# The finish of the second block's depthwise convolution for its fourth channel chunk: GpSimd's share of the taps, its signal to VectorE, and where VectorE joins the partial sums

A Trainium2 kernel in raw Bass, reviewed for correctness before it was run.

## The reference

~~~python
import jax, jax.numpy as jnp
from jax import lax
import numpy as np
D_MODEL = 1024
BATCH = 1
SEQ = 256
DEPTH = 2
CHUNK = 64
D_MIX = D_MODEL
POOL_WINDOWS = (2, 4, 8, 16)
N_POOL_GROUPS = len(POOL_WINDOWS)
D_POOL = D_MIX // 4
POOL_GC = D_POOL // N_POOL_GROUPS
D_SGU = D_MIX // 2
SGU_HEADS = 4
SGU_HD = D_SGU // SGU_HEADS
SGU_BLOCK = 128
D_CONV = D_MIX - D_POOL - D_SGU
CONV_W = 3
D_IN = D_POOL + 2 * D_SGU + 3 * D_CONV
SPLITS = (D_POOL, D_POOL + D_SGU, D_POOL + 2 * D_SGU, D_POOL + 2 * D_SGU + D_CONV, D_POOL + 2 * D_SGU + 2 * D_CONV)
D_FF = (7 * D_MODEL) // 2
N_EXPERTS = 8
TOP_K = 2
N_DENSE = (DEPTH + 1) // 2
N_MOE = DEPTH // 2
EPS = 1e-6
def rmsnorm(x, g):
    xf = x.astype(jnp.float32)
    y = xf * lax.rsqrt(jnp.mean(xf * xf, axis=-1, keepdims=True) + EPS)
    return (y * g.astype(jnp.float32)).astype(x.dtype)
def layernorm(x, g, b):
    xf = x.astype(jnp.float32)
    mu = jnp.mean(xf, axis=-1, keepdims=True)
    var = jnp.mean(jnp.square(xf - mu), axis=-1, keepdims=True)
    y = (xf - mu) * lax.rsqrt(var + EPS)
    return (y * g.astype(jnp.float32) + b.astype(jnp.float32)).astype(x.dtype)
def swiglu(h, w_gate, w_up, w_down):
    return (jax.nn.silu(h @ w_gate) * (h @ w_up)) @ w_down
def pool_mixer(a, pool_w, pool_scale):
    bsz, seq, _ = a.shape
    af = a.astype(jnp.float32).reshape(bsz, seq, N_POOL_GROUPS, POOL_GC)
    cs = jnp.cumsum(af, axis=1)
    pos = jnp.arange(seq)
    outs = []
    for g, w in enumerate(POOL_WINDOWS):
        c = cs[:, :, g]
        c_prev = jnp.pad(c, ((0, 0), (w, 0), (0, 0)))[:, :seq]
        count = jnp.minimum(pos + 1, w).astype(jnp.float32)[None, :, None]
        outs.append((c - c_prev) / count - af[:, :, g])
    d = jnp.stack(outs, axis=2).astype(a.dtype)
    y = jnp.einsum("bsgc,gcd->bsgd", d, pool_w)
    return y.reshape(bsz, seq, D_POOL) * pool_scale
def sgu_mixer(u, v, ln_g, ln_b, w_s, b_s):
    bsz, seq, _ = u.shape
    n_blk = seq // SGU_BLOCK
    vn = layernorm(v, ln_g, ln_b).reshape(bsz, n_blk, SGU_BLOCK, SGU_HEADS, SGU_HD)
    cid = jnp.arange(SGU_BLOCK) // CHUNK
    mask = (cid[:, None] >= cid[None, :]).astype(w_s.dtype)
    mixed = jnp.einsum("hij,bnjhc->bnihc", w_s * mask, vn) + b_s.T[None, None, :, :, None]
    return u * mixed.reshape(bsz, seq, D_SGU)
def short_conv_mixer(gb, gc, xc, conv_w):
    z = gc * xc
    zc = lax.conv_general_dilated(
        z, conv_w[:, None, :], window_strides=(1,), padding=[(CONV_W - 1, 0)],
        dimension_numbers=("NWC", "WIO", "NWC"), feature_group_count=D_CONV)
    return gb * zc
def token_mixer(h, w_in, pool_w, pool_scale, sgu_ln_g, sgu_ln_b, sgu_w, sgu_b, conv_w, group_g, w_out):
    p = h @ w_in
    a, u, v, gb, gc, xc = jnp.split(p, list(SPLITS), axis=-1)
    y_a = pool_mixer(a, pool_w, pool_scale)
    y_b = sgu_mixer(u, v, sgu_ln_g, sgu_ln_b, sgu_w, sgu_b)
    y_c = short_conv_mixer(gb, gc, xc, conv_w)
    y = jnp.concatenate([
        rmsnorm(y_a, group_g[:D_POOL]),
        rmsnorm(y_b, group_g[D_POOL:D_POOL + D_SGU]),
        rmsnorm(y_c, group_g[D_POOL + D_SGU:]),
    ], axis=-1)
    return y @ w_out
def moe_ffn(h, router_w, router_b, w_gate, w_up, w_down):
    bsz, seq, d = h.shape
    t = h.reshape(bsz * seq, d)
    logits = t.astype(jnp.float32) @ router_w.astype(jnp.float32) + router_b.astype(jnp.float32)
    top_v, top_i = lax.top_k(logits, TOP_K)
    gates = jax.nn.softmax(top_v, axis=-1)
    combine = jnp.sum(jax.nn.one_hot(top_i, N_EXPERTS, dtype=jnp.float32) * gates[..., None], axis=1)
    out = jnp.zeros((bsz * seq, d), jnp.float32)
    for e in range(N_EXPERTS):
        y_e = swiglu(t, w_gate[e], w_up[e], w_down[e])
        out = out + combine[:, e:e + 1] * y_e.astype(jnp.float32)
    return out.astype(h.dtype).reshape(bsz, seq, d)
def first_inputs(seed: int = 0) -> dict:
    key = jax.random.key(seed)
    ks = jax.random.split(key, 24)
    def nrm(k, shape, scale):
        return jax.random.normal(k, shape, jnp.float32) * scale
    return {
        "x": nrm(ks[0], (BATCH, SEQ, D_MODEL), 1.0),
        "norm1_g": 1.0 + nrm(ks[1], (DEPTH, D_MODEL), 0.05),
        "w_in": nrm(ks[2], (DEPTH, D_MODEL, D_IN), D_MODEL ** -0.5),
        "pool_w": nrm(ks[3], (DEPTH, N_POOL_GROUPS, POOL_GC, POOL_GC), POOL_GC ** -0.5),
        "pool_scale": 1.0 + nrm(ks[4], (DEPTH, D_POOL), 0.1),
        "sgu_ln_g": 1.0 + nrm(ks[5], (DEPTH, D_SGU), 0.05),
        "sgu_ln_b": nrm(ks[6], (DEPTH, D_SGU), 0.02),
        "sgu_w": nrm(ks[7], (DEPTH, SGU_HEADS, SGU_BLOCK, SGU_BLOCK), SGU_BLOCK ** -0.5),
        "sgu_b": 1.0 + nrm(ks[8], (DEPTH, SGU_HEADS, SGU_BLOCK), 0.05),
        "conv_w": nrm(ks[9], (DEPTH, CONV_W, D_CONV), CONV_W ** -0.5),
        "group_g": 1.0 + nrm(ks[10], (DEPTH, D_MIX), 0.05),
        "w_out": nrm(ks[11], (DEPTH, D_MIX, D_MODEL), D_MIX ** -0.5),
        "norm2_g": 1.0 + nrm(ks[12], (DEPTH, D_MODEL), 0.05),
        "ffn_w_gate": nrm(ks[13], (N_DENSE, D_MODEL, D_FF), D_MODEL ** -0.5),
        "ffn_w_up": nrm(ks[14], (N_DENSE, D_MODEL, D_FF), D_MODEL ** -0.5),
        "ffn_w_down": nrm(ks[15], (N_DENSE, D_FF, D_MODEL), D_FF ** -0.5),
        "router_w": nrm(ks[16], (N_MOE, D_MODEL, N_EXPERTS), D_MODEL ** -0.5),
        "router_b": nrm(ks[17], (N_MOE, N_EXPERTS), 0.01),
        "moe_w_gate": nrm(ks[18], (N_MOE, N_EXPERTS, D_MODEL, D_FF), D_MODEL ** -0.5),
        "moe_w_up": nrm(ks[19], (N_MOE, N_EXPERTS, D_MODEL, D_FF), D_MODEL ** -0.5),
        "moe_w_down": nrm(ks[20], (N_MOE, N_EXPERTS, D_FF, D_MODEL), D_FF ** -0.5),
        "final_g": 1.0 + nrm(ks[21], (D_MODEL,), 0.05),
    }
def first_block(x, norm1_g, w_in, pool_w, pool_scale, sgu_ln_g, sgu_ln_b, sgu_w, sgu_b, conv_w,
              group_g, w_out, norm2_g, ffn_w_gate, ffn_w_up, ffn_w_down, router_w, router_b,
              moe_w_gate, moe_w_up, moe_w_down, final_g):
    for l in range(DEPTH):
        h = rmsnorm(x, norm1_g[l])
        x = x + token_mixer(h, w_in[l], pool_w[l], pool_scale[l], sgu_ln_g[l], sgu_ln_b[l],
                            sgu_w[l], sgu_b[l], conv_w[l], group_g[l], w_out[l])
        h = rmsnorm(x, norm2_g[l])
        j = l // 2
        if l % 2 == 0:
            x = x + swiglu(h, ffn_w_gate[j], ffn_w_up[j], ffn_w_down[j])
        else:
            x = x + moe_ffn(h, router_w[j], router_b[j], moe_w_gate[j], moe_w_up[j], moe_w_down[j])
    return rmsnorm(x, final_g)
Q_BLOCK = 128
D_MIX_2 = D_MODEL
N_HEADS = 8
QK_NOPE = 64
QK_ROPE = 32
QK_DIM = QK_NOPE + QK_ROPE
V_DIM = 64
Q_LORA = 384
KV_LORA = 256
ATTN_W = N_HEADS * V_DIM
CONV_W_2 = D_MIX_2 - ATTN_W
CONV_K = 31
D_FF_2 = 2816
ROPE_THETA = 10000.0
IN_COLS = Q_LORA + KV_LORA + QK_ROPE + 2 * CONV_W_2
def rms_norm(x, g):
    xf = x.astype(jnp.float32)
    y = xf * lax.rsqrt(jnp.mean(xf * xf, axis=-1, keepdims=True) + EPS)
    return (y * g.astype(jnp.float32)).astype(x.dtype)
def layer_norm(x, g, b):
    xf = x.astype(jnp.float32)
    mu = jnp.mean(xf, axis=-1, keepdims=True)
    xc = xf - mu
    y = xc * lax.rsqrt(jnp.mean(xc * xc, axis=-1, keepdims=True) + EPS)
    return (y * g.astype(jnp.float32) + b.astype(jnp.float32)).astype(x.dtype)
def swiglu_2(x, w_gate, w_up, w_down):
    return (jax.nn.silu(x @ w_gate) * (x @ w_up)) @ w_down
def rope_tables(seq_len):
    pos = jnp.arange(seq_len, dtype=jnp.float32)
    inv_freq = 1.0 / (ROPE_THETA ** (jnp.arange(0, QK_ROPE, 2, dtype=jnp.float32) / QK_ROPE))
    ang = pos[:, None] * inv_freq[None, :]
    return jnp.cos(ang), jnp.sin(ang)
def apply_rope(x, cos, sin):
    xf = x.astype(jnp.float32)
    half = QK_ROPE // 2
    x1, x2 = xf[..., :half], xf[..., half:]
    c, s = cos[None, :, None, :], sin[None, :, None, :]
    out = jnp.concatenate([x1 * c - x2 * s, x1 * s + x2 * c], axis=-1)
    return out.astype(x.dtype)
def chunk_causal_attention(q, k, v):
    b, h, s, _ = q.shape
    scale = QK_DIM ** -0.5
    outs = []
    for i in range(s // Q_BLOCK):
        q0 = i * Q_BLOCK
        k_end = q0 + Q_BLOCK
        qs = q[:, :, q0:k_end]
        ks = k[:, :, :k_end]
        vs = v[:, :, :k_end]
        scores = jnp.einsum('bhqd,bhkd->bhqk', qs, ks).astype(jnp.float32) * scale
        q_chunk = (q0 + jnp.arange(Q_BLOCK)) // CHUNK
        k_chunk = jnp.arange(k_end) // CHUNK
        allowed = k_chunk[None, :] <= q_chunk[:, None]
        scores = jnp.where(allowed[None, None], scores, -1e30)
        probs = jax.nn.softmax(scores, axis=-1).astype(vs.dtype)
        outs.append(jnp.einsum('bhqk,bhkd->bqhd', probs, vs))
    out = jnp.concatenate(outs, axis=1)
    return out.reshape(b, s, h * V_DIM)
def mla_group(c_q_raw, c_kv_raw, k_pe_raw, q_lat_g, w_uq, kv_lat_g, w_ukv, q_g, k_g, cos, sin):
    b, s, _ = c_q_raw.shape
    q = (rms_norm(c_q_raw, q_lat_g) @ w_uq).reshape(b, s, N_HEADS, QK_DIM)
    kv = (rms_norm(c_kv_raw, kv_lat_g) @ w_ukv).reshape(b, s, N_HEADS, QK_NOPE + V_DIM)
    k_nope, v = kv[..., :QK_NOPE], kv[..., QK_NOPE:]
    k_pe = jnp.broadcast_to(k_pe_raw[:, :, None, :], (b, s, N_HEADS, QK_ROPE))
    k = jnp.concatenate([k_nope, k_pe], axis=-1)
    q = rms_norm(q, q_g)
    k = rms_norm(k, k_g)
    q = jnp.concatenate([q[..., :QK_NOPE], apply_rope(q[..., QK_NOPE:], cos, sin)], axis=-1)
    k = jnp.concatenate([k[..., :QK_NOPE], apply_rope(k[..., QK_NOPE:], cos, sin)], axis=-1)
    q = jnp.transpose(q, (0, 2, 1, 3))
    k = jnp.transpose(k, (0, 2, 1, 3))
    v = jnp.transpose(v, (0, 2, 1, 3))
    return chunk_causal_attention(q, k, v)
def conv_group(u_raw, conv_w, conv_b, ln_g, ln_b):
    a, g = u_raw[..., :CONV_W_2], u_raw[..., CONV_W_2:]
    u = a * jax.nn.sigmoid(g)
    y = lax.conv_general_dilated(
        u, conv_w[:, None, :].astype(u.dtype),
        window_strides=(1,), padding=[(CONV_K - 1, 0)],
        dimension_numbers=('NWC', 'WIO', 'NWC'),
        feature_group_count=CONV_W_2)
    y = y + conv_b
    return jax.nn.silu(layer_norm(y, ln_g, ln_b))
def second_inputs(seed: int = 0) -> dict:
    key = jax.random.key(seed)
    ks = jax.random.split(key, 24)
    L, D, F = DEPTH, D_MODEL, D_FF_2
    def w(k, shape, fan_in):
        return jax.random.normal(k, shape, jnp.float32) * (fan_in ** -0.5)
    def gain(k, shape):
        return 1.0 + 0.02 * jax.random.normal(k, shape, jnp.float32)
    def bias(k, shape):
        return 0.02 * jax.random.normal(k, shape, jnp.float32)
    return {
        "x": jax.random.normal(ks[0], (BATCH, SEQ, D), jnp.float32),
        "ffn1_norm": gain(ks[1], (L, D)),
        "ffn1_w_gate": w(ks[2], (L, D, F), D),
        "ffn1_w_up": w(ks[3], (L, D, F), D),
        "ffn1_w_down": w(ks[4], (L, F, D), F),
        "mix_norm": gain(ks[5], (L, D)),
        "w_in": w(ks[6], (L, D, IN_COLS), D),
        "q_latent_norm": gain(ks[7], (L, Q_LORA)),
        "w_uq": w(ks[8], (L, Q_LORA, N_HEADS * QK_DIM), Q_LORA),
        "kv_latent_norm": gain(ks[9], (L, KV_LORA)),
        "w_ukv": w(ks[10], (L, KV_LORA, N_HEADS * (QK_NOPE + V_DIM)), KV_LORA),
        "q_norm": gain(ks[11], (L, QK_DIM)),
        "k_norm": gain(ks[12], (L, QK_DIM)),
        "conv_w": w(ks[13], (L, CONV_K, CONV_W_2), CONV_K),
        "conv_b": bias(ks[14], (L, CONV_W_2)),
        "conv_ln_g": gain(ks[15], (L, CONV_W_2)),
        "conv_ln_b": bias(ks[16], (L, CONV_W_2)),
        "w_out": w(ks[17], (L, D_MIX_2, D), D_MIX_2),
        "ffn2_norm": gain(ks[18], (L, D)),
        "ffn2_w_gate": w(ks[19], (L, D, F), D),
        "ffn2_w_up": w(ks[20], (L, D, F), D),
        "ffn2_w_down": w(ks[21], (L, F, D), F),
        "post_norm": gain(ks[22], (L, D)),
    }
def second_block(x, ffn1_norm, ffn1_w_gate, ffn1_w_up, ffn1_w_down, mix_norm, w_in,
              q_latent_norm, w_uq, kv_latent_norm, w_ukv, q_norm, k_norm,
              conv_w, conv_b, conv_ln_g, conv_ln_b, w_out,
              ffn2_norm, ffn2_w_gate, ffn2_w_up, ffn2_w_down, post_norm):
    cos, sin = rope_tables(x.shape[1])
    o_kv = Q_LORA
    o_pe = Q_LORA + KV_LORA
    o_cv = Q_LORA + KV_LORA + QK_ROPE
    for l in range(DEPTH):
        x = x + 0.5 * swiglu_2(rms_norm(x, ffn1_norm[l]), ffn1_w_gate[l], ffn1_w_up[l], ffn1_w_down[l])
        h = rms_norm(x, mix_norm[l])
        p = h @ w_in[l]
        attn = mla_group(p[..., :o_kv], p[..., o_kv:o_pe], p[..., o_pe:o_cv],
                         q_latent_norm[l], w_uq[l], kv_latent_norm[l], w_ukv[l],
                         q_norm[l], k_norm[l], cos, sin)
        conv = conv_group(p[..., o_cv:], conv_w[l], conv_b[l], conv_ln_g[l], conv_ln_b[l])
        x = x + jnp.concatenate([attn, conv], axis=-1) @ w_out[l]
        x = x + 0.5 * swiglu_2(rms_norm(x, ffn2_norm[l]), ffn2_w_gate[l], ffn2_w_up[l], ffn2_w_down[l])
        x = rms_norm(x, post_norm[l])
    return x
def setup_inputs(seed=0):
    out = dict(first_inputs(seed))
    for name, value in second_inputs(seed + 1).items():
        if name != "x":
            out[name + "_2"] = value
    return out
def reference(
    x, norm1_g, w_in, pool_w, pool_scale, sgu_ln_g, sgu_ln_b, sgu_w, sgu_b, conv_w, group_g,
    w_out, norm2_g, ffn_w_gate, ffn_w_up, ffn_w_down, router_w, router_b, moe_w_gate, moe_w_up,
    moe_w_down, final_g, ffn1_norm_2, ffn1_w_gate_2, ffn1_w_up_2, ffn1_w_down_2, mix_norm_2,
    w_in_2, q_latent_norm_2, w_uq_2, kv_latent_norm_2, w_ukv_2, q_norm_2, k_norm_2, conv_w_2,
    conv_b_2, conv_ln_g_2, conv_ln_b_2, w_out_2, ffn2_norm_2, ffn2_w_gate_2, ffn2_w_up_2,
    ffn2_w_down_2, post_norm_2,
):
    x = first_block(
        x, norm1_g, w_in, pool_w, pool_scale, sgu_ln_g, sgu_ln_b, sgu_w, sgu_b, conv_w, group_g,
        w_out, norm2_g, ffn_w_gate, ffn_w_up, ffn_w_down, router_w, router_b, moe_w_gate,
        moe_w_up, moe_w_down, final_g,
    )
    return second_block(
        x, ffn1_norm_2, ffn1_w_gate_2, ffn1_w_up_2, ffn1_w_down_2, mix_norm_2, w_in_2,
        q_latent_norm_2, w_uq_2, kv_latent_norm_2, w_ukv_2, q_norm_2, k_norm_2, conv_w_2,
        conv_b_2, conv_ln_g_2, conv_ln_b_2, w_out_2, ffn2_norm_2, ffn2_w_gate_2, ffn2_w_up_2,
        ffn2_w_down_2, post_norm_2,
    )
_drawn_inputs = setup_inputs
def setup_inputs(seed=0):
    import zlib
    import numpy as np
    out = dict(_drawn_inputs(seed))
    spreads = {}
    factors = {'sgu_ln_b': 2.846,
     'router_b': 3.614,
     'ffn1_norm_2': 4.349,
     'mix_norm_2': 4.208,
     'q_latent_norm_2': 8.0,
     'kv_latent_norm_2': 8.0,
     'q_norm_2': 8.0,
     'k_norm_2': 8.0,
     'conv_ln_g_2': 4.111,
     'conv_ln_b_2': 4.411,
     'ffn2_norm_2': 5.109}
    for name, (base, spread) in spreads.items():
        noise = np.random.default_rng([zlib.crc32(name.encode()), seed]).standard_normal(out[name].shape)
        drawn = base * np.exp(spread * noise) if base else spread * noise
        out[name] = __import__('jax').numpy.asarray(drawn.astype(out[name].dtype))
    for name, factor in factors.items():
        out[name] = (out[name] * factor).astype(out[name].dtype)
    return out
~~~

## The kernel before

This version passed the check below.

Parts that the change does not touch are left out, as marked.

~~~python
from contextlib import ExitStack
import numpy as np
import concourse.bass as bass
from concourse import mybir
F32 = mybir.dt.float32
F32R = mybir.dt.float32r
I32 = mybir.dt.int32
ACT = mybir.ActivationFunctionType
ALU = mybir.AluOpType
AX = mybir.AxisListType.X
P = 128
T = 256
TT = T // P
D = 1024
KD = D // P
F1 = 3584
F2 = 2816
FW = 256
NE = 8
PIECE = KD * FW
RING = 6
HRING = 3
EPS = 1e-6
DP, DS, DC = 256, 512, 256
WINDOWS = (2, 4, 8, 16)
PAD = 16
SH = 4
CW = 3
NH, QK, NOPE, ROPE, VD = 8, 96, 64, 32, 64
QL, KVL = 384, 256
CK = 31
CK_V = 15
CK_B = 8
CK_P = 26
CPAD = CK - 1
TOKW = QL + KVL + ROPE
NEG = -1e30
SCALE = float(QK) ** -0.5
THETA = 10000.0
STEPS1 = F1 // FW
WIDE = 2 * FW
STEPSW = F1 // WIDE
# ... lines 43 to 48 left out
CONV_A, CONV_G = QL + KVL + ROPE, QL + KVL + ROPE + 512
# ... lines 50 to 53 left out
GATED = (0, 1, 2, 9)
# ... lines 55 to 88 left out
def chan_rows():
# ... lines 90 to 100 left out
    for l in range(2):
# ... lines 102 to 108 left out
        put(0, ("sb", l), "sgu_b", l, SH)
        put(1 + l, ("cw2", l), "conv_w_2", l, CK * 4)
    return rows
def build(nc, A, rope, hide, g_rows, y_rows, out):
    stages = plan()
    with ExitStack() as ctx:
        def sb(name, shape, dt=F32):
            return ctx.enter_context(nc.sbuf_tensor(name, shape, dt))
        def sem(name):
            return ctx.enter_context(nc.semaphore(name))
# ... lines 119 to 125 left out
        diag = nc.alloc_sbuf_tensor_at("diag", [P, CK_P - CK_V, P], F32, offset=nc.sbuf_base)
        ptap = nc.alloc_sbuf_tensor_at("ptap", [P, 2, T], F32, offset=nc.sbuf_base + 4 * (CK_P - CK_V) * P)
        part = sb("part", [P, 2, T])
        gsum = sb("gsum", [P, 2, T])
# ... lines 130 to 146 left out
        rbc = sb("rbc", [P, T])
        rbc2 = sb("rbc2", [P, T])
        junk = sb("junk", [P, TT, D], mybir.dt.bfloat16)
        ropet = sb("ropet", [P, TT, ROPE])
# ... lines 151 to 194 left out
        ARENA = 53 * 1024
# ... lines 196 to 239 left out
        upad = s3("upad", [P, 4, CPAD + T])
        acc = s3("acc", [P, 4, T])
        at_p = base + s3.at
        latsq = nc.alloc_sbuf_tensor_at("latsq", [P, 5, T], F32, offset=at_p)
# ... lines 244 to 259 left out
        banks = ctx.enter_context(nc.psum_tensor("banks", [P, 8, 512], F32))
        bank = [banks[:, i, :] for i in range(8)]
        DOWN = (2, 3, 4, 5)
        GATE, UP, TURNED_H = 0, 1, 7
        GATE2, UP2 = 0, 6
        LAST_BANKS = (6, 7, 4, 5)
        TURN = (6, 7, 2, 4)
        R_BANK = 5
# ... lines 268 to 312 left out
        E = {}
# ... lines 314 to 349 left out
        HALVES = ((0, 0), (0, 1), (1, 0), (1, 1))
# ... lines 351 to 355 left out
        V_BANKS, U_BANKS = (0, 1), (6, 7)
        EDGES, MIDDLE = (0, 1, 6, 7), (2, 3, 4, 5)
        KV_BANKS = ((0, 2), (1, 3))
        Q_BANKS = ((4, 6), (7, 5))
        QT_BANKS = (6, 7, 2, 3)
        GATE_BANKS = (0, 1, 3, 4)
        KEYS = QK + 2
        Y_BANKS = (4, 0, 1, 5)
        CAT_BANKS, C_BANKS = (4, 0), (6, 1)
# ... lines 365 to 380 left out
        SPILL = dict(kind="moe", layer=0, n=STEPSW, B=RING, S=1)
# ... lines 382 to 617 left out
        def act_last_norm(act):
            nc.scalar.preload_act_table(ACT.Sqrt)
            M = len(real)
# ... lines 621 to 758 left out
        def act_mix2(act, st):
# ... lines 760 to 766 left out
            def gated(c):
                act.wait_ge(ev("gate_out"), 8 * l + 2 * c + 1)
                nc.scalar.activation(acc[:, c, :], acc[:, c, :], ACT.Sigmoid).then_inc(ev("gate_act"), 1)
                first_tap(c)
            def gated_tanh(c):
                act.wait_ge(ev("gate_out"), 8 * l + 2 * c + 1)
                nc.scalar.activation(acc[:, c, :], acc[:, c, :], ACT.Tanh, scale=0.5).then_inc(ev("gate_act"), 1)
            def first_tap(c):
                act.wait_ge(ev("gate_out"), 8 * l + 2 * c + 2)
                nc.scalar.activation(acc[:, c, :], upad[:, c, 0:T], ACT.Identity, scale=col(("cw2", l), c),
                                     bias=col(("cb", l), c)).then_inc(ev("gate_act"), 1)
            for c in range(3):
# ... lines 779 to 888 left out
            for b in range(2):
                act.wait_ge(ev("cat_turned"), 4 * l + 3 + b)
                for i in range(2):
                    c = 2 * b + i
                    nc.scalar.activation(acc[:, c, :], bank[b][:, i * T:i * T + T], ACT.Silu,
                                         scale=col(("clg", l), c), bias=col(("clb", l), c)).then_inc(achain, 1)
                act.wait_ge(achain, 4 * l + 2 * b + 2)
                nc.scalar.copy(xh[:, 4 + 2 * b:6 + 2 * b, :], acc[:, 2 * b:2 * b + 2, :]).then_inc(ev("cath_out"), 1)
            act_hi(act, main, B + 13, 0)
        @block.scalar
# ... lines 899 to 1366 left out
        def pe_mix2(pe, st):
# ... lines 1368 to 1499 left out
            def turn_att():
                pe.wait_ge(ev("att_ready"), 2 * l + 2)
                pe_turn(pe, xn, (None, 0), range(2, 4), ev("cat_turned"))
                for t in range(TT):
                    for c in range(4):
                        mm = pe.transpose(bank[C_BANKS[t]][:, c * P:c * P + P], acc[:, c, t * P:t * P + P], ident[:, :])
                mm.then_inc(ev("c_turned"), 1)
            def turn_c():
# ... lines 1508 to 1575 left out
        def _(pool):
# ... lines 1577 to 1603 left out
                (lng[:], A["sgu_ln_g"][0].partition_broadcast(P)),
                (lnb[:], A["sgu_ln_b"][0].partition_broadcast(P)),
                (psc[:], A["pool_scale"][0].partition_broadcast(P)),
                (qkg[:, :, 0, :], A["q_norm_2"].partition_broadcast(P)),
                (qkg[:, :, 1, :], A["k_norm_2"].partition_broadcast(P)),
                (routw[:], A["router_w"][0].rearrange("(k p) e -> p k e", p=P)),
                (routb[:], A["router_b"][0].partition_broadcast(P)),
            ]
            assert len(small) == N_SMALL
            pool.wait_ge(main.raw_full[1], 16)
            for r in range(2):
                for l in range(2):
                    pool.dma_start(poolw[64 * r:64 * r + 64, l, :, 64 * r:64 * r + 64],
                                  A["pool_w"][l, r::2].rearrange("c i o -> i c o")).then_inc(ev("poolw_in"), 16)
            for dst, src in small:
                pool.dma_start(dst, src).then_inc(ev("small_in"), 16)
            pool.dma_start(wsT[:], A["sgu_turned"]).then_inc(ev("ws_in"), 16)
            pool.wait_ge(ev("y_raw"), 2)
            for dst, name in ((lng, "sgu_ln_g"), (lnb, "sgu_ln_b"), (psc, "pool_scale")):
                pool.dma_start(dst[:], A[name][1].partition_broadcast(P)).then_inc(ev("small1_in"), 16)
            pool.wait_ge(ev("const_vec"), 1)
            pool.wait_ge(ev("ws_in"), 16)
            for rows, r in [(g_rows, r) for r in range(1, NE)] + [(y_rows, r) for r in range(NE - 1, NE + 1)]:
                for h in range(2):
                    pool.dma_start(rows[r * P:r * P + P, h * 512:h * 512 + 512],
                                   zeros[:, :].bitcast(F32)).then_inc(ev("ws_in"), 16)
            load_gain(0)
            pool.wait_ge(ev("moe_xg"), TT)
            load_gain(1)
            pool.wait_ge(ev("rows_known"), 1)
            pool.wait_ge(ev("ws_in"), 16 + 16 * 2 * (NE + 1))
            for t in range(TT):
                pool.wait_ge(ev("h2h_out"), TT + t + 1)
                for k in range(2):
                    pool.indirect_dma_start(g_rows[:, :], bass.IndirectOffsetOnAxis(row_of[:, k, t:t + 1], 0), xn[:, t, :],
                                            None, bounds_check=NE * P - 1,
                                            oob_is_err=False).then_inc(ev("rows_moved"), 16)
            pool.wait_ge(ev("rows_moved"), 16 * 2 * TT)
            pool.wait_ge(ev("y_stored"), 16 * NE)
            moe = next(st for st in stages if st["kind"] == "moe")
            for k in range(2):
                for t in range(TT):
                    pool.wait_ge(main.multiplied, moe["B"] + 6 * (STEPSW * (NE - 1) + 1 + TT * k + t))
                    pool.indirect_dma_start(yg[:, k, t, :], None, y_rows[:, :],
                                            bass.IndirectOffsetOnAxis(row_of[:, k, t:t + 1], 0)).then_inc(ev("rows_moved"), 16)
            for l in range(2):
                pool.wait_ge(ev("xg_done"), TT * (l + 1))
                load_gain(2 + l)
                st = next(st for st in stages if st["kind"] == "mix2" and st["layer"] == l)
                pool.wait_ge(x_done, 4 * st["M"])
                for k in range(CK_V, CK_P):
                    g.tensor_scalar(diag[:, k - CK_V, :], ident[:, :], col(("cw2", l), 4 * k + 3), None,
                                    ALU.mult).then_inc(ev("diag_made"), 1)
                pool.wait_ge(main.multiplied, st["B"] + 9)
                pool.dma_start(qkT[QK:KEYS, :, :], hide).then_inc(ev("mask_in"), 16)
                pool.wait_ge(ev("gate_out"), 8 * (l + 1))
                for k in range(CK_P, CK):
                    link(g.tensor_scalar(ptap[:, k > CK_P, :], upad[:, 3, k:k + T], col(("cw2", l), 4 * k + 3), None,
                                         ALU.mult))
                    if k > CK_P:
                        link(g.tensor_tensor(ptap[:, 0, :], ptap[:, 0, :], ptap[:, 1, :], ALU.add))
                g.tensor_copy(ptap[:, 1, 0:1], ptap[:, 0, 0:1]).then_inc(ev("pool_taps"), 1)
        @block.vector
        def _(dve):
            v = nc.vector
            count = [0]
            def note(ins):
                count[0] += 1
                ins.then_inc(chain, 1)
            def settle():
                dve.wait_ge(chain, count[0])
            def link(ins):
                note(ins)
                settle()
            marks = [0]
            def mark(s, inc=1):
                v.memset(touch[:, marks[0]:marks[0] + 1], 0.0).then_inc(s, inc)
                marks[0] += 1
            def lo_piece(S, c, i, n=PIECE):
                dve.wait_ge(S.hi_done, split_no(S, c) + 1 + 6 * i)
                v.tensor_tensor(lo[:, c % RING, 0:n], raw[:, c % RING, 0:n], hi[:, hslot(S, c), 0:n].bitcast(F32),
                                ALU.subtract).then_inc(S.lo_done, 1)
            def lo_half(c, n):
                dve.wait_ge(main.hi_done, split_no(main, c) + 1)
                ks = [w[:].rearrange("p (k s c) -> p k s c", k=KD, s=2)[:, :, n, :]
                      for w in (lo[:, c % RING, 0:PIECE], raw[:, c % RING, 0:PIECE], hi[:, hslot(main, c), 0:PIECE])]
                v.tensor_tensor(ks[0], ks[1], ks[2].bitcast(F32),
                                ALU.subtract).then_inc(main.lo_done if n else ev("lo_first"), 1)
            def lo_part(c, n):
                ks = slice(n * PIECE // 2, (n + 1) * PIECE // 2)
                dve.wait_ge(main.hi_done, split_no(main, c) + 1)
                v.tensor_tensor(lo[:, c % RING, ks], raw[:, c % RING, ks], hi[:, hslot(main, c), ks].bitcast(F32),
                                ALU.subtract).then_inc(main.lo_done if n else ev("lo_half"), 1)
            def hidden(S, c, i, t):
                dve.wait_ge(S.sg_done, t + 1)
                dve.wait_ge(S.multiplied, c + 4 + 6 * i)
                dve.wait_ge(S.hl_done, t)
                v.tensor_tensor(flat(hf), flat(sg), bank[UP][:, :], ALU.mult).then_inc(S.hf_done, 1)
            def rest_h(S, t, high=hh, low=hl):
                dve.wait_ge(S.hh_done, t + 1)
                v.tensor_tensor(flat(low), turned_h(), flat(high).bitcast(F32), ALU.subtract).then_inc(S.hl_done, 1)
            def wide_of(S, st, e):
                B, S0, i0 = st["B"], st["S"] + st["n"] * e, st["n"] * e
                def step(j, m, q, adds=None, two=None, four=None):
                    c, r = wide_at(B, m), wide_rows_at(B, m - 1)
                    for n in range(4):
                        lo_piece(S, c + n, i0 + q)
                        if n == 1 and two:
                            two()
                    if four:
                        four()
                    if adds:
                        for b in range(3):
                            adds(b)
                    lo_piece(S, r, i0 + q)
                    rest_h(S, S0 + j - 1)
                    lo_piece(S, r + 1, i0 + q)
                    hidden(S, c, i0 + q, S0 + j)
                    if adds:
                        adds(3)
                return step
            def gate_sum(f):
                dve.wait_ge(part_done, 2 * f + 1)
                v.tensor_tensor(gsum[:, :, :], both(GATE2), part[:, :, :], ALU.add).then_inc(gsum_made, 1)
            def ffn(st):
# ... lines 1729 to 1771 left out
                rest(0)
                settle()
                in_steps(dve, n, step)
            def turned_rest_x(M, chunks):
# ... lines 1776 to 1849 left out
            def last_norm(n):
                M = len(real)
# ... lines 1852 to 1871 left out
            def mix1(st):
# ... lines 1873 to 1878 left out
                note(v.tensor_tensor(apad[:, :, PAD:], bank[1][:, :].rearrange("p (c t) -> p c t", c=2), rbc_over(2),
                                     ALU.mult))
                link(v.tensor_tensor(rbc2[:, :], rbc[:, :], rbc[:, :], ALU.mult))
                N = PAD + T
                link(v.tensor_tensor(w2[:, :, 1:N], apad[:, :, 1:N], apad[:, :, 0:N - 1], ALU.add))
# ... lines 1884 to 1886 left out
                for g, wsum in enumerate((w2, w4, w8, w16)):
                    pr, c = slice(g % 2 * 64, g % 2 * 64 + 64), g // 2
                    note(v.tensor_tensor(dT[pr, c, :], wsum[pr, c, PAD:N], invc[pr, c, :], ALU.mult))
                settle()
                v.tensor_tensor(dT[:, :, :], dT[:, :, :], apad[:, :, PAD:N], ALU.subtract).then_inc(ev("group_in"), 1)
                lo_piece(main, B + 4, 0)
                dve.wait_ge(main.multiplied, B + 3)
                link(v.tensor_tensor(gcT[:, :, :], bank[7][:, :].rearrange("p (c t) -> p c t", c=2),
                                     rbc2[:, :].unsqueeze(1).to_broadcast([P, 2, T]), ALU.mult))
                link(v.tensor_tensor(zpad[:, :, CW - 1:], gcT[:, :, :], bank[2][:, :].rearrange(
                    "p (c t) -> p c t", c=2), ALU.mult))
                for c in range(2):
                    note(v.tensor_scalar(zc[:, c, :], zpad[:, c, 0:T], col(("cw", l), c), None, ALU.mult))
                settle()
                for k in range(1, CW):
                    for c in range(2):
                        ins = v.scalar_tensor_tensor(zc[:, c, :], zpad[:, c, k:k + T], col(("cw", l), 2 * k + c),
                                                     zc[:, c, :], ALU.mult, ALU.add)
                        note(ins)
                    settle()
                mark(ev("group_in"))
                lo_piece(main, B + 5, 0)
# ... lines 1909 to 1938 left out
                for t in range(TT):
                    note(v.bn_stats(bns[:, t, 0, :], bank[V_BANKS[t]][:, :]))
                settle()
                for t in range(TT):
                    note(v.bn_aggr(bna[:, t, :], bns[:, t, 0, :]))
                settle()
                link(v.tensor_tensor(rstd[:, 4:6], rstd[:, 0:2], rstd[:, 0:2], ALU.mult))
                v.tensor_tensor(rstd[:, 4:6], rstd[:, 4:6], bna[:, :, 1], ALU.mult).then_inc(ev("v_var"), 1)
# ... lines 1947 to 1950 left out
                for t in range(TT):
                    note(v.tensor_scalar(vn[:, t, :], bank[V_BANKS[t]][:, :], bna[:, t, 0:1], rstd[:, 2 + t:3 + t],
                                         ALU.subtract, ALU.mult))
                settle()
                for t in range(TT):
                    note(v.tensor_tensor(vn[:, t, :], vn[:, t, :], lng[:, :], ALU.mult))
                settle()
                for t in range(TT):
                    v.tensor_tensor(vn[:, t, :], vn[:, t, :], lnb[:, :], ALU.add).then_inc(ev("vn_out"), 1)
# ... lines 1960 to 1975 left out
            def router(st):
                note(v.memset(rank[:], -1.0))
                dve.wait_ge(ev("logit_out"), 2)
                for t in range(TT):
                    note(v.scalar_tensor_tensor(logit[:, t, :], bank[1][:, t * NE:t * NE + NE], rstd[:, t:t + 1],
                                                routb[:, :], ALU.mult, ALU.add))
                settle()
                mine = logit[:, :, :].unsqueeze(3).to_broadcast([P, TT, NE, NE])
                other = logit[:, :, :].unsqueeze(2).to_broadcast([P, TT, NE, NE])
# ... lines 1985 to 1987 left out
                note(v.tensor_tensor(b1, other, mine, ALU.is_gt))
                settle()
                link(v.tensor_tensor(b2, b2, earlier[:, :, :].unsqueeze(1).to_broadcast([P, TT, NE, NE]), ALU.mult))
                link(v.tensor_tensor(b1, b1, b2, ALU.add))
# ... lines 1992 to 2004 left out
                for t in range(TT):
                    note(v.scalar_tensor_tensor(rank[:, t, 0, 0:NE], bank[7][:, t * NE:t * NE + NE], 1.0, sel[:, t, :],
                                                ALU.add, ALU.mult))
                settle()
                for t in range(TT):
                    note(v.tensor_scalar(rank[:, t, 1, 0:NE], rank[:, t, 0, 0:NE], -1.0 - P, None, ALU.add))
                settle()
                for t in range(TT):
                    note(v.tensor_scalar(rank[:, t, 0, 0:NE], rank[:, t, 0, 0:NE], -1.0, None, ALU.add))
                settle()
                pick_of(main, 0, 0)
                dve.wait_ge(ev("total_out"), 1)
# ... lines 2017 to 2019 left out
            def gate_values():
# ... lines 2021 to 2024 left out
                for t in range(TT):
                    note(v.tensor_scalar(gates[:, t, :], gates[:, t, :], rden[:, t:t + 1], None, ALU.mult))
                settle()
            def rows_of():
                at, fits = big[:, :, 0:NE], big[:, :, NE:2 * NE]
                note(v.tensor_tensor(at, rank[:, :, 0, 0:NE], first_row[:, :].unsqueeze(1).to_broadcast([P, TT, NE]),
                                     ALU.add))
                note(v.tensor_scalar(fits, rank[:, :, 0, 0:NE], float(P), None, ALU.is_lt))
                settle()
                link(v.tensor_tensor(at, at, fits, ALU.mult))
                for k in range(2):
                    for n, of in enumerate((at, gates[:, :, :])):
                        part_of = big2[:, :, (2 * k + n) * NE:(2 * k + n + 1) * NE]
                        note(v.scalar_tensor_tensor(part_of, place[:, :, :], float(k), of, ALU.is_equal, ALU.mult))
                settle()
                for k in range(2):
                    for n, of in enumerate((row_sum, gate_of)):
                        note(v.tensor_reduce(of[:, k, :], big2[:, :, (2 * k + n) * NE:(2 * k + n + 1) * NE], AX, ALU.add))
                settle()
                v.tensor_scalar(row_of[:, :, :], row_sum[:, :, :], float(NE * P), None, ALU.add).then_inc(ev("rows_known"), 1)
            def pick_of(S, pass_, e):
# ... lines 2046 to 2058 left out
            def experts(S, st, pass_):
# ... lines 2060 to 2078 left out
                def add_rows(k, t):
                    if not (k or t):
                        dve.wait_ge(ev("rows_moved"), 2 * 16 * 2 * TT)
                    elif t == 0:
                        settle()
                    note(v.scalar_tensor_tensor(x[:, t, :], yg[:, k, t, :], gate_of[:, k, t:t + 1], x[:, t, :],
                                                ALU.mult, ALU.add))
# ... lines 2086 to 2137 left out
            def last_results(done):
                settle()
                for b in range(2):
                    dve.wait_ge(main.yh_done, 2 * NE - 1 + b)
# ... lines 2142 to 2148 left out
            def mix2(st):
# ... lines 2150 to 2153 left out
                for g, n in enumerate((QL, KVL)):
                    note(v.scalar_tensor_tensor(r2t[:, g, :], rstd[:, 0:2], 1.0 / n, rstd[:, 0:2], ALU.mult, ALU.mult))
                done, tap_at, ready, end = [1, 1, 1, 1, CK_B], [0] * 5, [0, 1, 2], (CK, CK, CK, CK_B, CK_V)
                def conv(n, chunks):
                    for _ in range(n):
                        left = [c for c in chunks if done[c] < end[c]]
# ... lines 2160 to 2163 left out
                        if c == 4:
                            if k == CK_B:
                                note(v.tensor_scalar(rbc2[:, :], upad[:, 3, k:k + T], col(("cw2", l), 4 * k + 3), None,
                                                     ALU.mult))
                            else:
                                dve.wait_ge(chain, tap_at[c])
                                note(v.scalar_tensor_tensor(rbc2[:, :], upad[:, 3, k:k + T], col(("cw2", l), 4 * k + 3),
                                                            rbc2[:, :], ALU.mult, ALU.add))
                            done[c], tap_at[c] = k + 1, count[0]
                            continue
                        if k == 1:
                            dve.wait_ge(ev("gate_act"), 8 * l + 2 * c + 2)
                        else:
                            dve.wait_ge(chain, tap_at[c])
                        note(v.scalar_tensor_tensor(acc[:, c, :], upad[:, c, k:k + T], col(("cw2", l), 4 * k + c),
                                                    acc[:, c, :], ALU.mult, ALU.add))
                        done[c], tap_at[c] = k + 1, count[0]
                def soft(ins):
                    note(ins)
                    n = count[0]
                    conv(1, ready)
                    dve.wait_ge(chain, n)
                def gate(c):
                    dve.wait_ge(main.multiplied, B + GATED[c] + 1)
                    v.tensor_tensor(acc[:, c, :], bank[GATE_BANKS[c]][:, 0:T], rbc[:, :],
                                    ALU.mult).then_inc(ev("gate_out"), 1)
                def value(c):
                    v.tensor_tensor(upad[:, c, CPAD:], acc[:, c, :], bank[GATE_BANKS[c]][:, T:2 * T],
                                    ALU.mult).then_inc(ev("gate_out"), 1)
                def gated(c):
                    gate(c)
                    conv(2, range(c))
                    dve.wait_ge(ev("gate_act"), 8 * l + 2 * c + 1)
                    link(v.tensor_tensor(acc[:, c, :], acc[:, c, :], rbc[:, :], ALU.mult))
                    value(c)
                def gate_turned(c):
                    dve.wait_ge(ev("gate3_mm"), l + 1)
                    v.tensor_tensor(acc[:, c, :], bank[GATE_BANKS[c]][:, 0:T], rbc[:, :],
                                    ALU.mult).then_inc(ev("gate_out"), 1)
                def gated_tanh(c):
                    dve.wait_ge(ev("gate_act"), 8 * l + 2 * c + 1)
                    note(v.scalar_tensor_tensor(acc[:, c, :], acc[:, c, :], 1.0, rbc[:, :], ALU.add, ALU.mult))
                    n = count[0]
                    conv(2, ready)
                    dve.wait_ge(chain, n)
                    dve.wait_ge(main.multiplied, B + GATED[c] + 1)
                    v.scalar_tensor_tensor(upad[:, c, CPAD:], acc[:, c, :], 0.5, bank[R_BANK][:, T:2 * T],
                                           ALU.mult, ALU.mult).then_inc(ev("gate_out"), 1)
                lo_piece(main, B + 2, 0)
# ... lines 2213 to 2217 left out
                gated(0)
                conv(9, (0,))
                gated(1)
                conv(9, (0, 1))
                gated(2)
                conv(24, ready)
                lo_piece(main, B + 9, 0)
                conv(16, ready)
                def k_out(n):
                    h, t = HALVES[n]
# ... lines 2228 to 2231 left out
                for n in range(2):
                    k_out(n)
                    conv(2, ready)
                dve.wait_ge(ev("lat_stat"), l + 1)
                stat = bank[R_BANK][:, T:T + 8].rearrange("p (g t x) -> p g t x", g=2, t=2)[:, :, :, 0]
# ... lines 2237 to 2256 left out
                note(v.tensor_tensor(lats2[:], lats[:], lats[:], ALU.mult))
                settle()
                note(v.tensor_tensor(ka, krt[:, 0], krt[:, 1], ALU.subtract))
                note(v.tensor_tensor(kb, krt[:, 2], krt[:, 3], ALU.add))
# ... lines 2261 to 2270 left out
                for t in range(TT):
                    ks = qk[:, t, NH:2 * NH, 0:NOPE]
                    note(v.tensor_tensor(ks, ks, rks[:, t, :].unsqueeze(2).to_broadcast([P, NH, NOPE]), ALU.mult))
                    ins = v.tensor_tensor(qk[:, t, NH:2 * NH, NOPE:QK], kpe[:, t, :].unsqueeze(1).to_broadcast(
                        [P, NH, ROPE]), hrstd[:, 1, t, :].unsqueeze(2).to_broadcast([P, NH, ROPE]), ALU.mult)
                    if t == 0:
                        note(ins)
                settle()
                ins.then_inc(ev("k_ready"), 1)
                for h in range(2):
                    dve.wait_ge(ev("q_out"), 4 * l + 2 * h + 2)
                    hs = slice(4 * h, 4 * h + 4)
                    xa, xb = qk[:, :, hs, NOPE:NOPE + half], qk[:, :, hs, NOPE + half:QK]
                    for n, a in enumerate((xa, xb, xa, xb)):
                        note(v.tensor_tensor(rt[:, n, :, hs, :], a, qrope[:, n, :, :].unsqueeze(2).to_broadcast(
                            [P, TT, 4, half]), ALU.mult))
                    settle()
                    v.tensor_tensor(xa, rt[:, 0, :, hs, :], rt[:, 1, :, hs, :], ALU.subtract)
                    ins = v.tensor_tensor(xb, rt[:, 2, :, hs, :], rt[:, 3, :, hs, :], ALU.add)
                    if h == 0:
                        conv(3, ready)
                ins.then_inc(ev("q_ready"), 1)
                dve.wait_ge(ev("head_sq"), 8 * (l + 1))
                v.tensor_tensor(hvar[:, 0], sums[:, 0], lats2[:, 0, :].unsqueeze(2).to_broadcast([P, TT, NH]),
                                ALU.mult).then_inc(ev("mix2_var"), 1)
                conv(4, ready)
                dve.wait_ge(ev("mix2_std"), 4 * l + 3)
                soft(v.reciprocal(hrstd[:, 0].rearrange("p t h -> p (t h)"), hstd[:, 0].rearrange("p t h -> p (t h)")))
                soft(v.tensor_tensor(hrstd[:, 0], hrstd[:, 0], lats[:, 0, :].unsqueeze(2).to_broadcast([P, TT, NH]),
                                     ALU.mult))
                note(v.tensor_scalar(prq[:], hrstd[:, 0], SCALE, None, ALU.mult))
                note(v.tensor_scalar(mrq[:], hrstd[:, 0], -SCALE, None, ALU.mult))
                settle()
                conv(3, ready)
                def att_half(n):
                    hs = slice(4 * n, 4 * n + 4)
                    dve.wait_ge(ev("att_out"), 8 * l + 4 * n + 4)
                    link(v.reciprocal(rsum[:, :, hs], psum_p[:, :].rearrange("p (t h) -> p t h", t=TT)[:, :, hs]))
                    v.tensor_tensor(xn[:, :, T * n:T * n + T].rearrange("p t (h d) -> p t h d", h=4),
                                    bank[6 + n][:, :].rearrange("p (t h d) -> p t h d", t=TT, h=4),
                                    rsum[:, :, hs].unsqueeze(3).to_broadcast([P, TT, 4, VD]),
                                    ALU.mult).then_inc(ev("att_ready"), 1)
                for h in range(NH):
                    dve.wait_ge(ev("score_out"), 8 * l + h + 1)
                    b = bank[h % 2]
                    note(v.tensor_reduce(nmax[:, 2 * h:2 * h + 1], b[:, 0:P], AX, ALU.max))
                    note(v.tensor_reduce(nmax[:, 2 * h + 1:2 * h + 2], b[:, P:3 * P], AX, ALU.max))
                    settle()
                    v.tensor_tensor(negm[:, 2 * h:2 * h + 2], nmax[:, 2 * h:2 * h + 2], mrq[:, :, h],
                                    ALU.mult).then_inc(ev("neg_max"), 1)
                    if h == 1:
                        gate_turned(3)
                    if h == 2:
                        gated_tanh(3)
                    if h == 3:
                        dve.wait_ge(ev("gate_out"), 8 * (l + 1))
                        ready.extend((3, 4))
                    if h == 7:
                        att_half(0)
                    conv((0, 4, 0, 4, 4, 1, 4, 4)[h], ready)
                    if h == 5:
                        lo_piece(main, B + 10, 0)
                def cat_rest(b, src, to):
                    dve.wait_ge(ev("cath_out"), 4 * l + b + 1)
                    v.tensor_tensor(xl[:, to:to + 2, :], src, xh[:, to:to + 2, :].bitcast(F32),
                                    ALU.subtract).then_inc(ev("catl_out"), 1)
                def att_rest(b):
                    cat_rest(b, bank[CAT_BANKS[b]][:, :].rearrange("p (c t) -> p c t", c=2), 2 * b)
                conv(200, ready)
                settle()
                link(v.tensor_tensor(rbc2[:, :], rbc2[:, :], acc[:, 3, :], ALU.add))
                dve.wait_ge(ev("pool_taps"), l + 1)
                link(v.tensor_tensor(rbc2[:, :], rbc2[:, :], ptap[:, 0, :], ALU.add))
                dve.wait_ge(ev("conv_mm"), l + 1)
                link(v.tensor_tensor(acc[:, 3, :], rbc2[:, :], bank[R_BANK][:, 0:T], ALU.add))
                att_rest(0)
                att_half(1)
                lo_piece(main, B + 11, 0)
                dve.wait_ge(ev("c_turned"), l + 1)
                for t in range(TT):
                    note(v.bn_stats(bns[:, t, 0, :], bank[C_BANKS[t]][:, :]))
                settle()
                note(v.bn_aggr(bna[:, 0, :], bns[:, 0, 0, :]))
                v.bn_aggr(bna[:, 1, :], bns[:, 1, 0, :]).then_inc(ev("mix2_var"), 1)
                att_rest(1)
                dve.wait_ge(ev("mix2_std"), 4 * l + 4)
                link(v.reciprocal(rstd[:, 2:4], std[:, 2:4]))
                for t in range(TT):
                    ins = v.tensor_scalar(xn[:, t, 512:1024], bank[C_BANKS[t]][:, :], bna[:, t, 0:1], rstd[:, 2 + t:3 + t],
                                          ALU.subtract, ALU.mult)
                ins.then_inc(ev("c_ready"), 1)
                lo_piece(main, B + 12, 0)
                for b in range(2):
                    cat_rest(2 + b, acc[:, 2 * b:2 * b + 2, :], 4 + 2 * b)
                lo_piece(main, B + 13, 0)
                lo_piece(main, B + MIX2_PIECES, 0)
                join(st, 1.0, B + MIX2_PIECES)
            def constants():
                v.memset(zeros[:].bitcast(F32), 0.0).then_inc(ev("const_vec"), 1)
                v.memset(eps[:, :], EPS).then_inc(ev("const_vec"), 1)
                for s, n in ((again.hi_done, RING), (again.lo_done, RING), (again.multiplied, RING),
                             (again.sg_done, 1), (again.hf_done, 1), (again.hh_done, 1), (again.hl_done, 1),
                             (again.added, 1), (main.added, 1), (ev("y_stored"), 16)):
                    mark(s, n)
                for s in range(RING):
                    mark(again.raw_full[s], 16)
                dve.wait_ge(ev("const_pool"), 1)
                for g, w in enumerate(WINDOWS):
                    pr, c = slice(g % 2 * 64, g % 2 * 64 + 64), g // 2
                    note(v.tensor_scalar(invc[pr, c, :], invc[pr, c, :], float(w), None, ALU.min))
                settle()
                link(v.reciprocal(invc[:], invc[:]))
            def later_constants():
                for st in real:
                    if post_before(st):
                        a, b = col(("gain", st["M"]), 0, KD), col(("post", post_before(st)["layer"]), 0, KD)
                        link(v.tensor_tensor(a, a, b, ALU.mult))
                note(v.tensor_tensor(fold[:, :], ident[0:2 * NE, 0:NE], ident[0:2 * NE, NE:2 * NE], ALU.add))
                mark(ev("const_vec"))
                dve.wait_ge(ev("ws_in"), 16)
                v.memset(wsT[64:P, :, :, 0:64].rearrange("p l h i -> p (l h) i"), 0.0).then_inc(ev("const_vec"), 1)
                dve.wait_ge(ev("const_vec"), N_VEC)
            constants()
            for n, done in enumerate((ev("hi_half"), main.hi_done)):
                dve.wait_ge(done, 1)
                ks = slice(n * PIECE // 2, (n + 1) * PIECE // 2)
                v.tensor_tensor(lo[:, 0, ks], raw[:, 0, ks], hi[:, 0, ks].bitcast(F32),
                                ALU.subtract).then_inc(main.lo_done if n else ev("lo_half"), 1)
                turned_rest_x(0, range(4 * n, 4 * n + 4))
            lo_piece(main, 1, 0)
            dve.wait_ge(ev("const_pool"), N_POOL)
            for st in real:
                k = st["kind"]
# ... lines 2404 to 2431 left out
N_SMALL = 8
N_POOL = 5
N_VEC = 4
NAMES = [
# ... lines 2436 to 2482 left out
def kernel(**inputs):
# ... lines 2484 to 2487 left out
    for name, a in laid_out(inputs).items():
        arrays[f"in_{name}"] = a
        A[name] = nc.dram_tensor(f"in_{name}", a.shape, mybir.dt.from_np(a.dtype), kind="ExternalInput").ap()
    arrays["rope_table"] = rope_tables()
    rope = nc.dram_tensor("rope_table", (T, ROPE), F32, kind="ExternalInput").ap()
    arrays["mask_rows"] = mask_rows()
    hide = nc.dram_tensor("mask_rows", (2, 2 * NH, T), F32, kind="ExternalInput").ap()
    out = nc.dram_tensor("out", (1, T, D), F32, kind="ExternalOutput").ap()
    y_rows = nc.dram_tensor("y_rows", ((NE + 1) * P, D), F32, kind="Internal").ap()
    g_rows = nc.dram_tensor("g_rows", (NE * P, D), F32, kind="Internal").ap()
# ... lines 2498 to 2500 left out
~~~

## The change

The fourth channel chunk of the 31-tap convolution is split over ScalarE (the first tap, into `acc[:, 3, :]`), VectorE (`acc[:, 3, :]` and `rbc2`), TensorE (`diag`) and GpSimd (`ptap`). The change lets GpSimd's last add raise `pool_taps` itself, which drops a wait and a one-column `tensor_copy` that served only as a marker. VectorE joins its two partial sums and GpSimd's sum in the last trip of the head loop, as soon as the scheduled taps are done. The catch-all `conv(200, ready)` after the loop is removed because the taps are already spread over the earlier calls.

~~~diff
--- before.py
+++ after.py
@@ -1660,10 +1660,12 @@
                 for k in range(CK_P, CK):
                     link(g.tensor_scalar(ptap[:, k > CK_P, :], upad[:, 3, k:k + T], col(("cw2", l), 4 * k + 3), None,
                                          ALU.mult))
                     if k > CK_P:
-                        link(g.tensor_tensor(ptap[:, 0, :], ptap[:, 0, :], ptap[:, 1, :], ALU.add))
-                g.tensor_copy(ptap[:, 1, 0:1], ptap[:, 0, 0:1]).then_inc(ev("pool_taps"), 1)
+                        ins = g.tensor_tensor(ptap[:, 0, :], ptap[:, 0, :], ptap[:, 1, :], ALU.add)
+                        if k < CK - 1:
+                            link(ins)
+                ins.then_inc(ev("pool_taps"), 1)
         @block.vector
         def _(dve):
             v = nc.vector
             count = [0]
@@ -2327,21 +2329,21 @@
                         ready.extend((3, 4))
                     if h == 7:
                         att_half(0)
                     conv((0, 4, 0, 4, 4, 1, 4, 4)[h], ready)
+                    if h == 7:
+                        settle()
+                        link(v.tensor_tensor(rbc2[:, :], rbc2[:, :], acc[:, 3, :], ALU.add))
+                        dve.wait_ge(ev("pool_taps"), l + 1)
+                        link(v.tensor_tensor(rbc2[:, :], rbc2[:, :], ptap[:, 0, :], ALU.add))
                     if h == 5:
                         lo_piece(main, B + 10, 0)
                 def cat_rest(b, src, to):
                     dve.wait_ge(ev("cath_out"), 4 * l + b + 1)
                     v.tensor_tensor(xl[:, to:to + 2, :], src, xh[:, to:to + 2, :].bitcast(F32),
                                     ALU.subtract).then_inc(ev("catl_out"), 1)
                 def att_rest(b):
                     cat_rest(b, bank[CAT_BANKS[b]][:, :].rearrange("p (c t) -> p c t", c=2), 2 * b)
-                conv(200, ready)
-                settle()
-                link(v.tensor_tensor(rbc2[:, :], rbc2[:, :], acc[:, 3, :], ALU.add))
-                dve.wait_ge(ev("pool_taps"), l + 1)
-                link(v.tensor_tensor(rbc2[:, :], rbc2[:, :], ptap[:, 0, :], ALU.add))
                 dve.wait_ge(ev("conv_mm"), l + 1)
                 link(v.tensor_tensor(acc[:, 3, :], rbc2[:, :], bank[R_BANK][:, 0:T], ALU.add))
                 att_rest(0)
                 att_half(1)
~~~

## The check

The check is the build for the chip, then a run in the instruction-level simulator with its race detector on. The run must end, and the outputs must be finite and agree with the reference within bounds. The ways it can end:

A. it passes
B. a data race: two accesses to the same memory (SBUF, PSUM or DRAM) that nothing orders, a PSUM bank conflict among them
C. a semaphore race: a wait that different increments can meet, or an increment or clear that is not ordered with a wait and can change what the wait sees
D. deadlock or hang: instructions wait on each other for ever, whether the build finds the cycle, the simulator stops, or the run times out
E. NaN or inf turns up in an output or on the way
F. wrong values: finite, but they differ from the reference by more than the check allows
G. a read of memory that was never written or still holds another tile's data, or an access out of bounds
H. the build refuses the kernel: no space, an operand or instruction that the hardware rules do not allow, or a check of the builder such as low-precision accumulation
I. the chip stops the program with an error

## The review, before the run

**Tap count without `conv(200, ready)` (least trusted).** `done` starts at `[1, 1, 1, 1, 8]` and `end` is `(31, 31, 31, 8, 15)`. Chunks 0 to 2 therefore need 90 taps, and entries 3 and 4 need 7 each, 104 in all.

- Visible calls up to the key half give 9 + 2 + 9 + 2 + 24 + 16 + 4 = 66. `gated(0)` passes an empty range and adds none.
- The query part adds 3 + 4, two `soft` calls and 3, reaching 78.
- Head trip 1 adds 4 and `gated_tanh(3)` adds 2, reaching 84 before `ready.extend((3, 4))`.
- Trips 3 to 7 offer 4 + 4 + 1 + 4 + 4 = 17.

If the omitted lines issue X taps, the work finishes when 84 + X is at least 87, so X must be at least 3. A larger X does no harm: once the 90 are done, 14 remain and 17 are on offer.

The omitted lines (2237 to 2256, 2261 to 2270) must hold the latent and key normalisations, since `mix2_std` is next awaited at `4 * l + 3`. The matching query code spends 4 taps before its wait and two more through `soft`. Three or more is very likely, but no shown line proves it. A shortfall would drop taps and give finite wrong values.

**VectorE order.** The moved block runs at the end of trip 7, the last trip. `if h == 5` does not fire there, and only function definitions follow before `conv_mm` is awaited. If `conv(200, ready)` emitted nothing, the VectorE stream is the same as before.

**`rbc2` and `acc[:, 3, :]`.** `settle()` waits for every chained tap, chunks 0 to 2 included. The two adds and the final add are linked. PE transposes `acc` only after `att_ready` reaches `2 * l + 2`; that increment comes from `att_half(1)`, later in VectorE's order than the final `link`. Safe.

**GpSimd adds.** k = 26 writes `ptap[:, 0, :]`; k = 27 to 30 write `ptap[:, 1, :]` and add it in. Every `tensor_scalar` is still linked, and the adds at k = 27, 28 and 29 are linked. The k = 30 add therefore starts after both its inputs have landed. This matters because the Trainium skill's Bass page calls same-engine waits often required; its GPSIMD Engine Reference says consecutive Pool instructions are no barrier between its cores, though here each core reads only what it wrote itself.

**`pool_taps`.** `ins` after the loop is the k = 30 add, which carries only this increment. There is one per layer, against `dve.wait_ge(ev("pool_taps"), l + 1)`. The same page says an instruction completes only when all eight cores have drained their writes. The increment therefore covers all of `ptap[:, 0, :]`, and the old marker is not needed.

**`ptap` reuse in layer 1.** GpSimd never waits on its own last add. VectorE waits for it in layer 0, and its linked read follows. Only afterwards does VectorE raise layer 1's `gate_out`, which GpSimd awaits at `8 * (l + 1)` before writing `ptap` again. That closes both write-after-write and write-after-read.

**Aliased memory.** `diag` and `ptap` are placed from `nc.sbuf_base`, over `part`, `gsum` and later tensors. The last GpSimd access was the marker and is now the add. Either one precedes the `pool_taps` wait, so later users keep their ordering.

**GpSimd's chain count.** One link fewer is issued per layer. No fixed target for GpSimd's chain is visible, and `link` as used steps relative to its own count, so layer 1 should continue consistently.

**Deadlock.** GpSimd's taps need `gate_out` at `8 * (l + 1)`, complete after `gated_tanh(3)` at h == 2. VectorE waits for `pool_taps` only at h == 7. There is no cycle.

**PSUM, shapes and numerics.** Bank accesses are unchanged. The sums join in the same order with the same fp32 operands. The deleted copy removes a read and a write and leaves nothing uninitialised.

Chances: A 83%, B 3%, C 1%, D 1%, E 0.5%, F 10%, G 0.5%, H 0.5%, I 0.5%.

Forecast: A

## The result

The version passed the check. It also gave the right result on a Trainium2 chip.

## An earlier try

An earlier version of this change failed with a data race:

~~~text
PsumBankConflict: PSUM bank conflict (core 0): PE WRITE(banks) and the earlier DVE READ(banks) both use PSUM bank 5, partitions 0-31, and nothing orders them: the earlier instruction is DVE instruction #1231 and engine PE is only synchronized with DVE instructions through #1230. Two engines may not access one 2048-byte PSUM bank within the same 32-partition quadrant at the same time, reads included and whether or not their bytes overlap (here partitions 0-127 on DVE and 0-127 on PE): the bank is one single-ported RAM per partition and the hardware does not arbitrate. On trn2 the NEFF runs to completion and NRT reports TRAINIUM_NC_ERROR_TYPE_PSUM_COLLISION (NRT_EXEC_COMPLETED_WITH_ERR, code 1004), a colliding read can return corrupted data and a colliding Activation or DVE write is mostly dropped; measured for every pairing of a PE write, an Activation read or write and a DVE read or write in one block, clean across quadrants and across banks. Order the two with a semaphore wait, or put them on different banks. (neuron-cc's scheduler fences such pairs, in a pass concourse does not run; Tile serializes the accesses to each PSUM bank.)
[cut]
~~~

From that version to this one:

~~~diff
--- before.py
+++ after.py
@@ -2337,21 +2337,21 @@
                         link(v.tensor_tensor(rbc2[:, :], rbc2[:, :], ptap[:, 0, :], ALU.add))
                     if h == 5:
                         lo_piece(main, B + 10, 0)
                 def cat_rest(b, src, to):
                     dve.wait_ge(ev("cath_out"), 4 * l + b + 1)
                     v.tensor_tensor(xl[:, to:to + 2, :], src, xh[:, to:to + 2, :].bitcast(F32),
                                     ALU.subtract).then_inc(ev("catl_out"), 1)
                 def att_rest(b):
                     cat_rest(b, bank[CAT_BANKS[b]][:, :].rearrange("p (c t) -> p c t", c=2), 2 * b)
-                att_rest(0)
                 dve.wait_ge(ev("conv_mm"), l + 1)
                 link(v.tensor_tensor(acc[:, 3, :], rbc2[:, :], bank[R_BANK][:, 0:T], ALU.add))
+                att_rest(0)
                 att_half(1)
                 lo_piece(main, B + 11, 0)
                 dve.wait_ge(ev("c_turned"), l + 1)
                 for t in range(TT):
                     note(v.bn_stats(bns[:, t, 0, :], bank[C_BANKS[t]][:, :]))
                 settle()
                 note(v.bn_aggr(bna[:, 0, :], bns[:, 0, 0, :]))
                 v.bn_aggr(bna[:, 1, :], bns[:, 1, 0, :]).then_inc(ev("mix2_var"), 1)
                 att_rest(1)
~~~

## Which parts matter

Each of these was run through the same check:

- the change without its part at lines 1664 to 1665 (from `link(g.tensor_tensor(ptap[:, 0, :], ptap[:, 0, :], ptap[:, 1, :], ALU.`) of the kernel before: passed the check
- the change without its part at lines 2331 to 2331 (from `if h == 5:`) of the kernel before: failed with a data race ("RaceCondition: Single-core race (core 0) / READ(rbc2) without proper synchronization with prior op WRITE(rbc2) which is DVE instruction #1227, but this READ is only synchronized with DVE instructions through #1224. / Prior Instruction I-12492 : DVE TensorScalarPtr wait:S[chain]>=276 out=[dt.float32@rbc2_set:[[256, 128], [1, 256]]] in=[dt.float32@upad_85_set+872:[[1144, 128], [1, 256]], dt.float32@chan_set+187:[[512, 128], [1, 1]], dt.float32@rbc2_set:[[256, 128], [1, 256]]] op0=AluOpType.mult reverse0=False op1=AluOpType.add reverse1=False apply_transpos")
- the change without its part at lines 2339 to 2343 (from `conv(200, ready)`) of the kernel before: gave wrong values ("output 0 (1, 256, 1024): relative error 4.548e-01 (under 2e-2 is asked for); farthest at (0, 236, 330): -0.7780185341835022 for 2.2173986434936523")

## Why

**VectorE's order is the same if the scheduled taps suffice.** In the kernel before, `conv(200, ready)`, `settle()` and the two `link` adds stood right after the head loop. Now the last three stand at the end of trip 7. `if h == 5` does not fire there, and only definitions follow. The effective change on VectorE is therefore the loss of `conv(200, ready)`.

**The tap budget.** From trip 3 the calls offer 4 + 4 + 1 + 4 + 4 = 17 taps, against 14 for entries 3 and 4. The visible calls leave at least three taps to lines not printed. The pass says the sum is right within the bound; no printed line proves it. A shortfall, for instance from smaller counts in the tuple, would give an incomplete convolution. That is not run.

**`settle()` before the joins.** The run without the block at `if h == 5:` raced: a read of `rbc2` was ordered only through #1224, while #1227 had written it. The printed operand is `upad_85_set+872`. Chunk 3 starts at 3 × 286 = 858, so the tap is k = 14, the last of entry 4. In the passing version `settle()` waits for that tap, and each later add is linked.

**One join only.** The run that kept the old lines after the loop had both copies. `acc[:, 3, :]` and `ptap[:, 0, :]` were then added to `rbc2` twice, which explains the relative error 4.548e-01.

**Bank 5, the real edge.** `R_BANK` is 5. The earlier try called `att_rest(0)` before the read of `bank[R_BANK][:, 0:T]`, and failed.

The earlier try and the run without the moved block share VectorE's stream up to the last tap. After the tap #1227 come the two adds (#1228, #1229), `att_rest(0)` (#1230) and the bank read (#1231). This assumes that both reports concern the same layer, that #1227 is the last tap issued and that waits are not numbered. The conflict report names exactly #1231 as the read and #1230 as the last instruction PE is ordered after.

The likely path is `catl_out`, which `cat_rest` raises. PE's wait and its bank 5 write are not printed. In the passing version the linked add comes first, so that signal also covers the read. Before the read, `dve.wait_ge(ev("conv_mm"), l + 1)` stands as it did in the kernel before; by its name it covers PE's convolution product.

**GpSimd's signal.** The inputs of the k = 30 add are linked, and `ins.then_inc(ev("pool_taps"), 1)` fires when that add completes. VectorE reads `ptap[:, 0, :]` only after waiting for `l + 1`. The run with the old marker kept also passed, so both forms passed the check. Putting the increment on an earlier add would release an incomplete sum; not run. Layer 1's reuse of `ptap` is held by `gate_out` at `8 * (l + 1)`, raised after layer 0's linked read.

**Not settled.** The number of taps issued in the omitted lines, whether `conv(200, ready)` ever emitted a tap, and which PE instruction writes bank 5 next.

## On a chip

This version also gave the right result on a Trainium2 chip, so nothing is known to be left open for that run. In general a chip result is weaker evidence on ordering than the detector: by the Trainium skill's PSUM page the hardware does not arbitrate bank collisions, and whether an unordered pair actually overlaps depends on timing. How many chip runs were made is not shown.

## The review in hindsight

The forecast was right. The deciding step was the comparison "If `conv(200, ready)` emitted nothing, the VectorE stream is the same as before", with the tap count reduced to X of at least 3. The count holds on the printed lines, and the review said openly that no shown line proves X. Its claim that `settle()` covers the outstanding taps is borne out by the run without the moved block.

One thing left unexplained: "Bank accesses are unchanged" closed the PSUM question by comparison alone. That is true of this change, and the kernel before had passed with the same order, but it does not say what keeps PE's next write of bank 5 behind VectorE's read. The printed code already suggested it. The linked add reading `bank[R_BANK][:, 0:T]` stands ahead of `att_rest(0)`, which raises `catl_out`. The earlier try put `att_rest(0)` first and raced, which shows that this order matters.

## What to carry to other kernels

When work moves along one engine's stream, check which signals it moves past: a PSUM read that slips behind a semaphore increment may no longer be covered when another engine rewrites the bank. When a catch-all flush is removed, count the scheduled work against the total and keep the wait for what is still in flight. When an accumulation moves, make sure the old copy is gone. Before dropping a marker instruction, check that the instruction which now carries the increment is the last to write the data, that its own inputs are ordered, and that every other write the marker stood for is still covered.
